# A change to a kernel

A Trainium2 kernel in raw Bass. Each change is traced through the code before it is run; then its result is given, and at the end why.

## The inputs

From the reference program:

~~~python
D_MODEL = 1024
BATCH = 1
SEQ = 256
DEPTH = 2
CHUNK = 64
D_PLE = 256
N_EVEN = (DEPTH + 1) // 2
N_ODD = DEPTH // 2
D_FF = 2816
A_HEADS = 8
A_KV_HEADS = 2
A_GROUP = A_HEADS // A_KV_HEADS
A_HEAD_DIM = 64
A_WIDTH = A_HEADS * A_HEAD_DIM
A_KV_WIDTH = A_KV_HEADS * A_HEAD_DIM
A_WINDOW = 128
A_PREV_CHUNKS = A_WINDOW // CHUNK
B_WIDTH = 512
B_BLOCKS = 8
B_BLOCK = B_WIDTH // B_BLOCKS
B_CONV = 4
RG_C = 8.0
AB_PROJ = A_WIDTH + 2 * A_KV_WIDTH + 2 * B_WIDTH
C_HEADS = 8
C_HEAD_DIM = 128
C_WIDTH = C_HEADS * C_HEAD_DIM
C_CONV = 4
C_PROJ = 4 * C_WIDTH + 2 * C_HEADS
DN_ALPHA = (2.0 * DEPTH) ** 0.25
DN_BETA = (8.0 * DEPTH) ** -0.25
LN_EPS = 1e-5
NORM_EPS = 1e-6
NEG = -1e30
GRID_W = 64
CTX_LEN = 256
HEAD_DIM = 64
A_GROUP_2 = A_HEADS // A_KV_HEADS
B_HEADS = 8
NA_ROWS = 8
NA_COLS = 16
Q_BLOCK = 128
ROPE_THETA = 10000.0
MLA_HEADS = 16
MLA_Q_LORA = 768
MLA_KV_LORA = 256
MLA_NOPE_DIM = 64
MLA_ROPE_DIM = 32
MLA_V_DIM = 64
CONV_WIDTH = 3
N_MOD = 6
EPS = 1e-6
def setup_inputs(seed=0):
    out = dict(first_inputs(seed))
    for name, value in second_inputs(seed + 1).items():
        if name != "x":
            out[name + "_2"] = value
    return out
def setup_inputs(seed=0):
    import zlib
    import numpy as np
    out = dict(_drawn_inputs(seed))
    spreads = {}
    factors = {'ple_bg': 8.0,
     'a_sinks': 8.0,
     'b_conv_b': 5.25,
     'b_ba': 8.0,
     'b_bx': 8.0,
     'c_norm_g': 8.0,
     'ctx_2': 5.83,
     'l0_q_gain_2': 8.0,
     'l0_k_gain_2': 8.0,
     'l0_rpb_2': 27.446,
     'l0_ln1_b_2': 2.795,
     'l0_conv_b_2': 8.0,
     'l0_ln2_b_2': 2.795,
     'l1_cq_gain_2': 8.0,
     'l1_ckv_gain_2': 8.0,
     'l1_w_uq_2': 5.629,
     'l1_ln1_b_2': 2.929,
     'l1_conv_b_2': 36.611,
     'l1_ln2_b_2': 2.867}
    for name, (base, spread) in spreads.items():
        noise = np.random.default_rng([zlib.crc32(name.encode()), seed]).standard_normal(out[name].shape)
        drawn = base * np.exp(spread * noise) if base else spread * noise
        out[name] = jnp.asarray(drawn.astype(out[name].dtype))
    for name, factor in factors.items():
        out[name] = (out[name] * factor).astype(out[name].dtype)
    return out
~~~

## The kernel

This version passes the check below. Parts that the changes do not touch are left out, as marked.

~~~python
from contextlib import ExitStack
import numpy as np
import concourse.bass as bass
from concourse import mybir
F32 = mybir.dt.float32
F32R = mybir.dt.float32r
ACT = mybir.ActivationFunctionType
ALU = mybir.AluOpType
AX = mybir.AxisListType
P = 128
D = 1024
KC = D // P
T = 256
# ... lines 14 to 35 left out
    ROW[_name] = _n
    _n += _count
N_ROWS = _n
PARAMS = (
    [(f"ln_{v}{i}{k}", KC) for i in range(2) for k in range(3) for v in "gb"]
    + [(f"ple_b{i}", KC) for i in range(2)]
    + [("sink", HEADS), ("b_cw", 16), ("b_cb", 4), ("b_ba", 4), ("b_bx", 4), ("b_lam", 4)]
    + [("c_cw", 96), ("c_alog", 1), ("c_dt", 1), ("c_ng", 1), ("cond", 16), ("ada_b0", 48), ("ada_b1", 48)]
    + [("q_gain", 1), ("k_gain", 1), ("cq_gain", 6), ("ckv_gain", 2)]
    + [(f"l{i}_ln{k}{v}", KC) for i in range(2) for k in (1, 2) for v in "gb"]
    + [(f"l{i}_cw", 3 * NT) for i in range(2)] + [(f"l{i}_cb", NT) for i in range(2)]
)
PCOL = {}
_n = 0
for _name, _count in PARAMS:
    PCOL[_name] = _n
    _n += _count
# ... lines 53 to 59 stand in the diff
    CCOL[_name] = _n
    _n += _count
N_CCOL = _n
RING = 5
SECTIONS = [("ada", 5), ("ffn1_0", 33), ("ada", 3), ("ab_in", 7), ("alibi", 2), ("ab_out", 4), ("ada", 3),
            ("ffn2_0", 33), ("ada", 3), ("ple_p_0", 1), ("ple_g_0", 4), ("ffn1_1", 33), ("ada", 3), ("c_in", 17),
            ("ada", 25), ("c_out", 4), ("ada", 3), ("ffn2_1", 33), ("ada", 3), ("ple_p_1", 1), ("ple_g_1", 4),
            ("l0_in", 9), ("rpb", 2), ("l0_out", 4), ("l0_ffn", 33), ("l0_ffn", 33),
            ("l1_in", 5), ("l1_uq", 6), ("l1_ukv", 2), ("l1_out", 4), ("l1_ffn", 33)]
FFNS = ["ffn1_0", "ffn2_0", "ffn1_1", "ffn2_1", "l0_x", "l0_c", "l1"]
RAW = {"ab_in": {2: 3}, "ple_p_0": {0: 8}, "c_in": {16: 1}, "ple_p_1": {0: 8},
       "l0_in": {0: 2, 1: 2, 2: 5, 3: 2, 4: 2, 5: 2, 6: 2, 7: 4, 8: 4}, "l0_out": {0: 2, 1: 2, 2: 2, 3: 2},
       "l1_in": {0: 2, 1: 2, 2: 2, 3: 2, 4: 1}, "l1_uq": dict.fromkeys(range(6), 2), "l1_ukv": {0: 8, 1: 8},
       "l1_out": dict.fromkeys(range(4), 2)}
SPLIT = {"ab_in": [0, 1, 3, 4, 5, 6], "ab_out": [0, 1, 2, 3], "ple_g_0": [0, 1, 2, 3], "ple_g_1": [0, 1, 2, 3],
         "c_in": list(range(16)), "c_out": [0, 1, 2, 3]}
# ... lines 76 to 79 left out
ADA_BANK = [0, 1, 2, 3, 5] + [6, 7, 3] * 4 + [6, 7, 5] + [6, 7] * 11 + [6, 7, 3] * 2
# ... lines 81 to 125 left out
ZIN = {k: i + 1 for i, k in enumerate(["ffn1_0", "ab", "ffn2_0", "ffn1_1", "c", "ffn2_1", "even", "l0_x", "l0_c",
# ... lines 127 to 142 left out
def build_program(nc, wstream, params, consts, xin, cin, pin, wab, out):
    with ExitStack() as top:
        pe, act, dve, pool, sp = nc.tensor, nc.scalar, nc.vector, nc.gpsimd, nc.sync
        sem = lambda name: top.enter_context(nc.semaphore(name))
        place = [-(-nc.sbuf_base // 32) * 32]
        def put(name, shape, dtype=F32, over=None):
            size = 4 * int(np.prod(shape))
            if over is None:
                at = place[0]
                place[0] += -(-size // 32) * 32
                assert place[0] <= nc.sbuf_usable_end, (name, place[0], nc.sbuf_usable_end)
            else:
                base, off = over
                at, room = spots[base]
                assert off + size <= room, (name, off, size, room)
                at += off
            spots[name] = (at, size)
            return nc.alloc_sbuf_tensor_at(name, [P] + list(shape), dtype, offset=at)
        spots = {}
        ring = put("ring", [RING, SLOT])
        X = put("X", [2, KC, T])
        Z = put("Z", [2, KC, T])
        H = put("H", [2, KC, T])
        big = put("big", [17408])
        wh = put("wh", [NB, KC, P], F32R, ("big", 0))
        wl = put("wl", [NB, KC, P], F32R, ("big", 24576))
        xs = put("xs", [KC, 2, T], F32R, ("big", 49152))
        hh = put("hh", [2, T], F32R, ("big", 65536))
        hl = put("hl", [2, T], F32R, ("big", 67584))
        PT_ = put("PT_", [2, 2, T])
        PV = put("PV", [N_PCOL])
        CN = put("CN", [N_CCOL])
        MOD = put("MOD", [2, 48, 2])
        rstd = put("rstd", [2 * T])
        lnv = put("lnv", [2 * T])
        hsc = put("hsc", [3, 4, T])
# ... lines 179 to 185 stand in the diff
        def const(name):
            return CN[:, CCOL[name]:CCOL[name] + dict(CONSTS)[name]]
        def pcol(name, i=0, n=1):
            return PV[:, PCOL[name] + i:PCOL[name] + i + n]
        ident, mean, ones = const("ident"), const("mean"), const("ones")
        flat = lambda buf, k: buf[:, 2 * k:2 * k + 2, :].rearrange("p a n -> p (a n)")
        row = lambda b: ps[:, b, 0:T]
        four = lambda b: ps[:, b, :].rearrange("p (u n) -> p u n", u=4)
        in_params, in_x, in_consts, in_p, in_ctx, in_wab, out_done = (
            sem(n) for n in ("in_params", "in_x", "in_consts", "in_p", "in_ctx", "in_wab", "out_done"))
        slot_loaded = [sem(f"slot_loaded{i}") for i in range(RING)]
        rows_written = [sem(f"rows_written{i}") for i in range(4)]
        high_part, low_part = sem("high_part_done"), sem("low_part_done")
        proj_done, raw_done = sem("proj_tile_done"), sem("raw_tile_done")
        gate_up_done, down_done = sem("gate_up_done"), sem("down_done")
        ada_done, ada_copied = sem("ada_slot_done"), sem("ada_copied")
        x_high, x_low = sem("x_high_done"), sem("x_low_done")
        silu_done, hidden_done = sem("silu_done"), sem("hidden_done")
# ... lines 204 to 209 left out
        modulated, mod_ready, mod_rows = sem("modulated"), sem("mod_ready"), sem("mod_transposed")
        cond_ready = sem("cond_ready")
# ... lines 212 to 218 left out
        def vdone(ins):
            count_v[0] += 1
            ins.then_inc(in_order_v, 1)
            dve.wait_ge(in_order_v, count_v[0])
# ... lines 223 to 245 left out
        def act_xhigh(src):
            for c in range(0, KC, 2):
                act.activation(xs[:, c:c + 2, 0, :], src[:, c:c + 2, :], ACT.Copy).then_inc(x_high, 1)
        def dve_xlow(name, src):
            k = 4 * XSPLITS.index(name)
            for q in range(4):
                c = slice(2 * q, 2 * q + 2)
                dve.wait_ge(x_high, k + q + 1)
                dve.tensor_tensor(xs[:, c, 1, :], src[:, c, :], xs[:, c, 0, :].bitcast(F32),
# ... lines 255 to 261 left out
                pe.matmul(row(b), wh[:, w, c, :], xs[:, c, 0, :], start=(c == 0), stop=False)
                pe.matmul(row(b), wl[:, w, c, :], xs[:, c, 0, :], start=False, stop=False)
                mm = pe.matmul(row(b), wh[:, w, c, :], xs[:, c, 1, :], start=False, stop=(c == KC - 1))
            mm.then_inc(proj_done, 1)
        def tile_done(i):
            name, value = TAKEN[i]
            return signal[name], value
        ada = {"mm": 0, "copied": 0}
        def pe_ada(n):
            for _ in range(n):
                a, c = divmod(ada["mm"], KC)
                ada["mm"] += 1
                b = ADA_BANK[a]
                if a == 0 and c == 0:
                    pe.wait_ge(cond_ready, 1)
                if c == 0:
                    pe.wait_ge(*loaded(ADA_AT[a]))
# ... lines 279 to 286 stand in the diff
            while KC * (ada["copied"] + 1) <= mms:
                a = ada["copied"]
                ada["copied"] += 1
# ... lines 290 to 310 stand in the diff
                vdone(dve.tensor_tensor(MOD[:, layer, :, :], ps[:, layer, 0:96].rearrange("p (t j) -> p t j", j=2),
                                        pcol(f"ada_b{layer}", 0, 48).unsqueeze(2).broadcast_to([P, 48, 2]), ALU.add))
                for part in (1, 4):
                    m = MOD[:, layer, 8 * part:8 * part + 8, :]
                    dve.tensor_scalar(m, m, 1.0, None, ALU.add).then_inc(mod_ready, 1)
        def pe_layer_norm(name, halves, fill=(0, 0)):
            i, N = LNS.index(name), T * halves
            z = lambda c: Z[:, 0, c, :] if halves == 1 else Z[:, :, c, :]
            h = lambda c: H[:, 0, c, :] if halves == 1 else H[:, :, c, :]
            for c in range(KC):
                pe.wait_ge(z_done, Z0[name] + (2 * c + 2 if name == "l0_1" else c + 1))
                mm = pe.matmul(ps[:, 4, 0:N], mean, z(c), start=(c == 0), stop=(c == KC - 1))
            mm.then_inc(mean_done, 1)
            pe_ada(fill[0])
            for c in range(KC):
                pe.wait_ge(squared, 4 * i + c // 2 + 1)
                mm = pe.matmul(ps[:, 5, 0:N], mean, h(c), start=(c == 0), stop=(c == KC - 1))
            mm.then_inc(var_done, 1)
            pe_ada(fill[1])
        def pairs(buf, halves, q):
            return buf[:, 0, 2 * q:2 * q + 2, :] if halves == 1 else buf[:, :, 2 * q:2 * q + 2, :]
        def spread(row_, halves):
            if halves == 1:
                return row_.unsqueeze(1).broadcast_to([P, 2, T])
            return row_.rearrange("p (j n) -> p j n", j=2).unsqueeze(2).broadcast_to([P, 2, 2, T])
        def dve_layer_norm(name, halves, eps):
# ... lines 337 to 342 left out
            dve.tensor_scalar(rstd[:, 0:N], ps[:, 5, 0:N], eps, None, ALU.add).then_inc(var_eps, 1)
            dve.wait_ge(rstd_done, i + 1)
            for q in range(4):
                z = pairs(Z, halves, q)
                dve.tensor_tensor(z, z, spread(rstd[:, 0:N], halves), ALU.mult).then_inc(z_normed, 1)
        def act_layer_norm(name, halves, g, b, ada_mms=0):
# ... lines 349 to 354 left out
            act.activation(lnv[:, 0:N], rstd[:, 0:N], ACT.Ln).then_inc(ln_done, 1)
            act.wait_ge(ln_done, i + 1)
            act.activation(rstd[:, 0:N], lnv[:, 0:N], ACT.Exp, scale=-0.5).then_inc(rstd_done, 1)
            for c in range(KC):
# ... lines 359 to 361 left out
                act.activation(x, z, ACT.Identity, scale=pcol(g, c), bias=pcol(b, c)).then_inc(x_done, 1)
# ... lines 363 to 367 left out
        def pe_ffn(f, name):
            i0 = TILE0[name]
            def three(out, wi, x_hi, x_lo, c, start):
                w = wi % NB
                pe.matmul(out, wh[:, w, c, :], x_hi, start=start, stop=False, skip_group_check=True)
                pe.matmul(out, wl[:, w, c, :], x_hi, start=False, stop=False, skip_group_check=True)
                return pe.matmul(out, wh[:, w, c, :], x_lo, start=False, stop=True, skip_group_check=True)
# ... lines 375 to 395 left out
        def act_ffn(f, name, half, src, conv=None):
# ... lines 397 to 399 left out
            act_xhigh(src)
            def hidden(t):
                n, k, gate = NT * f + t, t % 4, ps[:, 4 + t % 4, 0:T]
                act.wait_ge(gate_up_done, n + 1)
                if conv is None:
                    act.activation(sg[:, k, :], gate, ACT.Silu).then_inc(silu_done, 1)
                else:
                    v = NT * (f - 4) + t
                    act.activation(cg[:, k, :], gate, ACT.Identity, scale=pcol(f"l{conv}_cw", NT + t),
                                   bias=pcol(f"l{conv}_cb", t)).then_inc(conv_mid, 1)
                    act.wait_ge(conv_side, 2 * v + 2)
                    act.activation(sg[:, k, :], cg[:, k, :], ACT.Silu).then_inc(silu_done, 1)
# ... lines 412 to 425 left out
        def dve_ffn(f, name, half, src, coef, conv=None):
            i0 = TILE0[name]
            dve_xlow(name, src)
            def hidden(t):
                n, k = NT * f + t, t % 4
                gate, up = ps[:, 4 + k, 0:T], ps[:, 4 + k, T:2 * T]
                if conv is not None:
                    v = NT * (f - 4) + t
                    dve.wait_ge(conv_mid, v + 1)
                    dve.scalar_tensor_tensor(cg[:, k, 1:T], gate[:, 0:T - 1], pcol(f"l{conv}_cw", t), cg[:, k, 1:T],
                                             ALU.mult, ALU.add).then_inc(conv_side, 1)
                    dve.wait_ge(conv_side, 2 * v + 1)
                    dve.scalar_tensor_tensor(cg[:, k, 0:T - 1], gate[:, 1:T], pcol(f"l{conv}_cw", 2 * NT + t),
                                             cg[:, k, 0:T - 1], ALU.mult, ALU.add).then_inc(conv_side, 1)
# ... lines 440 to 457 left out
            for c in range(KC):
                y, z = ps[:, c // 2, (c % 2) * T:(c % 2 + 1) * T], Z[:, half, c, :]
                dve.scalar_tensor_tensor(z, y, coef(c), z, ALU.mult, ALU.add).then_inc(z_done, 1)
# ... lines 461 to 478 left out
        def dve_softplus(use, src, sign, dst, tmp, tmp2):
            vdone(dve.tensor_scalar(dst, src, sign, None, ALU.mult))
            vdone(dve.tensor_scalar(tmp, dst, -1.0, None, ALU.mult))
            dve.tensor_tensor(tmp, tmp, dst, ALU.min).then_inc(sp_v, 1)
            dve.wait_ge(sp_a, 2 * use + 1)
            dve.tensor_scalar(tmp2, tmp2, 1.0, None, ALU.add).then_inc(sp_v, 1)
            dve.wait_ge(sp_a, 2 * use + 2)
            vdone(dve.tensor_scalar(dst, dst, 0.0, None, ALU.max))
            vdone(dve.tensor_tensor(dst, dst, tmp, ALU.add))
# ... lines 488 to 496 left out
        def pe_attention(A):
# ... lines 498 to 500 left out
            for i in range(n + 3):
# ... lines 502 to 506 left out
                if 0 <= j < n:
# ... lines 508 to 511 left out
                    for k in range(4):
                        mm = pe.transpose(ps[:, b, k * P:(k + 1) * P], pb[j % 3][:, k * P:(k + 1) * P], ident)
                    mm.then_inc(transposed, 1)
                j = i - 3
                if 0 <= j < n:
# ... lines 517 to 520 left out
                    for g in range(G):
                        half, blocks = A["halves"](j)[g], 4 // G
                        for k in range(blocks):
                            blk = g * blocks + k
                            mm = pe.matmul(ps[64 * half:64 * half + 64, b, 0:P], A["v"](j, k, g),
                                           pt[j % 3][:, blk * P:(blk + 1) * P], start=(k == 0), stop=(k == blocks - 1),
                                           skip_group_check=True)
                    mm.then_inc(valued, 1)
                    outs += A["end"](j)
        def dve_attention(A, beside=()):
            n, G, base = A["n"], A["G"], ATT0[A["name"]]
            K, outs = 512 // G, 0
            for i in range(n + 3):
                j = i - 1
                if 0 <= j < n:
                    den, rd, es = (att_small[:, j % 3, 2 * m:2 * m + G] for m in (1, 2, 3))
                    dve.wait_ge(exped, base + j + 1)
                    if A["sink"]:
                        vdone(dve.tensor_tensor(den, den, es, ALU.add))
                    vdone(dve.reciprocal(rd, den))
# ... lines 541 to 544 left out
                if i < n:
# ... lines 546 to 549 left out
                    if A["sink"]:
                        vdone(top_)
# ... lines 552 to 586 left out
        ab_q, ab_k, ab_v = (put(n, s, over=("free", o)) for n, s, o in
                            (("ab_q", [4, T], 0), ("ab_k", [T], 4096), ("ab_v", [2, P], 5120)))
        ab_w = put("ab_w", [8, P], over=("free", 6144))
        ab_cols = put("ab_cols", [40], over=("free", 10240))
        ab_y = put("ab_y", [8, T], over=("X", 8192))
        ab_xb, ab_bg = put("ab_xb", [4, T], over=("Z", 8192)), put("ab_bg", [4, T], over=("Z", 12288))
        ab_tr, ab_ti = put("ab_tr", [4, T], over=("H", 8192)), put("ab_ti", [4, T], over=("H", 12288))
        ab_bx = put("ab_bx", [4, T + 3], over=("H", 0))
        ab_la, ab_a, ab_m1 = (put(n, [4, T], over=("hsc", 4096 * i)) for i, n in enumerate(("ab_la", "ab_a", "ab_m1")))
# ... lines 596 to 603 left out
        def ab_scores(i, banks):
# ... lines 605 to 608 left out
            for g in range(2):
                r, o = slice(64 * g, 64 * g + 64), ps[:, banks[g], 0:T]
                pe.matmul(o, ab_q[r, h, qt * P:(qt + 1) * P], ab_k[r, :], start=True, stop=False)
                mm = pe.matmul(o, ident, slot(n)[:, (2 * h + g) * T:(2 * h + g + 1) * T], start=False, stop=True)
            return mm
        att_ab = dict(name="ab", n=8, G=2, scores=ab_scores, halves=lambda i: (0, 1), new=lambda i: True,
                      end=lambda i: True, sink=lambda i: [pcol("sink", 2 * (i % 4) + g) for g in range(2)],
# ... lines 616 to 693 left out
        def dve_mixer_ab():
# ... lines 695 to 707 left out
            dve.tensor_scalar(ab_nsink, pcol("sink", 0, 8), -1.0, None, ALU.mult).then_inc(*lru_v("nsink"))
            dve.wait_ge(*lru_v.at("nsink"))
            def gate_columns():
                dve.tensor_scalar(ab_hba, pcol("b_ba", 0, 4), 0.5, None, ALU.mult)
                dve.tensor_scalar(ab_hbx, pcol("b_bx", 0, 4), 0.5, None, ALU.mult)
                dve_softplus(0, pcol("b_lam", 0, 4), -1.0, ab_sp, ab_e1, ab_e2)
                dve.tensor_scalar(ab_c4, ab_sp, -4.0, None, ALU.mult).then_inc(*lru_v("c4"))
            def convolve(t):
                xt = ab_xb[:, t, :]
                vdone(dve.tensor_scalar(xt, ab_bx[:, t, 0:T], pcol("b_cw", t), pcol("b_cb", t), ALU.mult, ALU.add))
                for tap in range(1, 4):
                    s = dve.scalar_tensor_tensor(xt, ab_bx[:, t, tap:tap + T], pcol("b_cw", tap * 4 + t), xt,
                                                 ALU.mult, ALU.add)
                    if tap < 3:
                        vdone(s)
                    elif t == 3:
                        s.then_inc(*lru_v("conv"))
            def gelu_cubic():
                z = ab_y[:, 4:8, :]
                dve.wait_ge(*lru_a.at("square"))
                vdone(dve.tensor_scalar(z, z, 0.044715, 1.0, ALU.mult, ALU.add))
                dve.tensor_tensor(z, z, ab_bg[:, :, :], ALU.mult).then_inc(*lru_v("cubic"))
            def gelu_last():
                dve.wait_ge(*lru_a.at("tanh"))
                dve.scalar_tensor_tensor(ab_bg[:, :, :], ab_y[:, 4:8, :], 1.0, ab_bg[:, :, :],
                                         ALU.add, ALU.mult).then_inc(*lru_v("gelu"))
            dve_attention(att_ab, [gate_columns, lambda: convolve(0), lambda: convolve(1), gelu_cubic,
                                   lambda: convolve(2), lambda: None, lambda: convolve(3), gelu_last])
            for t in range(4):
                dve.wait_ge(*lru_a.at(("gate", t)))
                s = dve.tensor_scalar(ab_la[:, t, :], ab_tr[:, t, :], 1.0, ab_c4[:, t:t + 1], ALU.add, ALU.mult)
# ... lines 739 to 741 left out
            vdone(dve.tensor_scalar(m1, tr, -1.0, 1.0, ALU.mult, ALU.add))
            vdone(dve.reciprocal(la, m1))
            dve.scalar_tensor_tensor(m1, tr, -2.0, la, ALU.mult, ALU.mult).then_inc(*lru_v("ratio"))
            dve.wait_ge(*lru_a.at("root"))
            vdone(dve.scalar_tensor_tensor(m1, ti, 1.0, ab_xb[:, :, :], ALU.add, ALU.mult))
            vdone(dve.scalar_tensor_tensor(m1, m1, 0.5, la, ALU.mult, ALU.mult))
            for t in range(4):
                s = dve.tensor_tensor_scan(ab_tr[:, t, :], ab_a[:, t, :], ab_m1[:, t, :], 0.0, ALU.mult, ALU.add)
            vdone(s)
# ... lines 751 to 760 left out
        def dve_add_branch(section, name, t, halves, coef):
# ... lines 762 to 767 left out
            for j in range(halves):
                z = Z[:, j, t, :]
                dve.scalar_tensor_tensor(z, ps[:, t % 4, j * T:(j + 1) * T], coef(j), z, ALU.mult,
                                         ALU.add).then_inc(z_done, 1)
        ple_pp, ple_th = (put(n, [8, T], over=(b, 8192)) for n, b in (("ple_pp", "X"), ("ple_th", "Z")))
        ple_hb = put("ple_hb", [2, 8], over=("free", 0))
# ... lines 774 to 785 left out
        def act_ple(i, after):
            t0 = TILE0[f"ple_g_{i}"]
            act.wait_ge(*x_normed(after))
# ... lines 789 to 798 left out
        def dve_ple(i):
            t0 = TILE0[f"ple_g_{i}"]
            dve.tensor_scalar(ple_hb[:, i, :], pcol(f"ple_b{i}", 0, 8), 0.5, None, ALU.mult).then_inc(ple_bias, 1)
# ... lines 802 to 807 left out
            for t in range(8):
                dve.wait_ge(ple_gate, 8 * i + t + 1)
                dve.scalar_tensor_tensor(ple_th[:, t, :], ple_th[:, t, :], 1.0, ple_pp[:, t, :], ALU.add,
                                         ALU.mult).then_inc(ple_sum, 1)
            for t in range(8):
                dve.wait_ge(ple_sum, 8 * i + t + 1)
                dve.scalar_tensor_tensor(X[:, 0, t, :], ple_th[:, t, :], 0.5, X[:, 0, t, :], ALU.mult,
                                         ALU.add).then_inc(x_ple, 1)
        c_q, c_k, c_v = (put(n, [8, T], over=(b, 8192)) for n, b in (("c_q", "X"), ("c_k", "Z"), ("c_v", "H")))
        c_z = put("c_z", [8, T], over=("free", 0))
        c_raw = put("c_raw", [4, T + 3], over=("free", 8192))
        c_tcol = put("c_tcol", [8, 8], over=("free", 12352))
        c_gl = put("c_gl", [8, 4], over=("free", 12608))
        c_small = put("c_small", [8], over=("free", 12736))
        Kd, KB, VB, attnT, Y = (put("c_" + n, [8, 2, P], over=("big", 8192 * i))
                                for i, n in enumerate(("Kd", "KB", "VB", "attnT", "Y")))
        nWT, kbT = KB, H[:, 0]
        c_qg = put("c_qg", [8, T], over=("big", 40960))
        c_sq, c_rn = put("c_sq", [8, T], over=("big", 49152)), put("c_rn", [8, T], over=("big", 57344))
        E, eD, LT, L, P0, P1, PT0, PT1 = (put("c_" + n, [4, P], over=("big", 49152 + 2048 * i)) for i, n in
                                          enumerate(("E", "eD", "LT", "L", "P0", "P1", "PT0", "PT1")))
        Pm, PTm = (P0, P1), (PT0, PT1)
        Tm, Ym = put("c_T", [4, P], over=("hsc", 8192)), put("c_Ym", [4, P], over=("hsc", 10240))
        S, vn = put("c_S", [8, P], over=("big", 49152)), put("c_vn", [8, P], over=("big", 53248))
        c_rn2 = put("c_rn2", [8, T], over=("X", 8192))
        R = lambda i: (hT, sg)[i // 4][0:8, i % 4, :]
        col = lambda j, half, h: c_tcol[:, 2 * j + half, h:h + 1]
        wide = lambda m: m.unsqueeze(1).broadcast_to([P, 4, P])
# ... lines 836 to 868 left out
        def act_rms(use, src, sq, rn, scale):
            for k in range(4):
                if use:
                    act.wait_ge(rms_sum, 4 * use - 4 + k + 1)
                act.activation(flat(sq, k), flat(src, k), ACT.Square, scale=scale).then_inc(rms_sq, 1)
# ... lines 874 to 879 left out
        def dve_rms(use, rn, apply):
            if use:
                dve.wait_ge(rms_ap, 4 * use)
            for k in range(4):
                dve.wait_ge(rms_sum, 4 * use + k + 1)
                dve.tensor_scalar(flat(rn, k), ps[:, k, :], 1e-6, None, ALU.add).then_inc(rms_eps, 1)
# ... lines 886 to 888 left out
        def pe_mixer_c():
# ... lines 890 to 908 left out
            for j, r in enumerate((1, 0, 5, 4)):
                for half in range(2):
                    at = (2 * j + half) * 8
                    mm = pe.transpose(ps[:, 1, at:at + 8], R(r)[:, half * P:(half + 1) * P], ident[0:8, 0:8])
# ... lines 913 to 919 left out
            sel = lambda h: ident[0:8, h:h + 1].broadcast_to([8, P])
# ... lines 921 to 925 left out
            for h in range(8):
# ... lines 927 to 930 left out
                for half in range(2):
                    ts_ = slice(half * P, (half + 1) * P)
                    pe.transpose(ps[:, b, ts_], c_k[:, h, ts_], ident)
                    mm = pe.transpose(ps[:, b + 1, ts_], c_v[:, h, ts_], ident)
# ... lines 935 to 947 left out
            for g in G4:
# ... lines 949 to 953 left out
                pe.matmul(ps[:, next_bank(), :], const("after"), E[:, :, :].rearrange("p u n -> p (u n)"), start=True,
# ... lines 955 to 960 left out
                for u in range(4):
                    mm = pe.transpose(ps[:, b, u * P:(u + 1) * P], LT[:, u, :], ident)
# ... lines 963 to 992 left out
            for n, (c, g) in enumerate(scan):
# ... lines 994 to 1022 left out
        def act_mixer_c():
# ... lines 1024 to 1029 left out
            def silu(t):
                act.wait_ge(c_conv, t + 1)
                qkv = (c_q, c_k, c_v)[t // 8][:, t % 8, :]
                act.activation(qkv, qkv, ACT.Silu).then_inc(*c_in_a(f"silu{t}"))
# ... lines 1034 to 1044 left out
            for t in range(8):
# ... lines 1046 to 1048 left out
                act.activation(c_z[:, t, :], row(t % 4), ACT.Silu).then_inc(*c_in_a(f"z{t}"))
            act.wait_ge(*raw_tile("c_in", 0))
            act.activation(R(0), ps[0:8, 0, 0:T], ACT.Tanh, scale=0.5).then_inc(*c_gate_a("tanh"))
            act.activation(c_small[0:8, 0:1], PV[0:8, PCOL["c_alog"]:PCOL["c_alog"] + 1],
# ... lines 1053 to 1093 left out
            for n, (c, g) in enumerate(scan):
# ... lines 1095 to 1111 left out
        def dve_mixer_c():
# ... lines 1113 to 1117 left out
            for t in range(24):
# ... lines 1119 to 1121 left out
                vdone(dve.tensor_scalar(qkv, raw[:, 0:T], pcol("c_cw", t), None, ALU.mult))
                for tap in range(1, 4):
                    s = dve.scalar_tensor_tensor(qkv, raw[:, tap:tap + T], pcol("c_cw", 24 * tap + t), qkv, ALU.mult,
                                                 ALU.add)
                    if tap < 3:
                        vdone(s)
# ... lines 1128 to 1131 left out
            dve.tensor_scalar(R(0), R(0), 1.0, 0.5, ALU.add, ALU.mult).then_inc(*c_gate_v("beta"))
            dve.tensor_scalar(R(2), ps[0:8, 0, T:2 * T], PV[0:8, PCOL["c_dt"]:PCOL["c_dt"] + 1], None,
                              ALU.add).then_inc(*c_gate_v("dt"))
# ... lines 1135 to 1138 left out
            vdone(dve.memset(R(7), 1.0))
            dve.wait_ge(*c_gate_v.at("g"))
            for c in range(4):
                cs = slice(c * CH, (c + 1) * CH)
                s = dve.tensor_tensor_scan(R(2)[:, cs], R(7)[:, cs], R(1)[:, cs], 0.0, ALU.mult, ALU.add)
# ... lines 1144 to 1155 left out
            for use, (buf, scale) in enumerate(((c_q, P ** -0.5), (c_k, 1.0))):
# ... lines 1157 to 1173 left out
            for g in G4:
# ... lines 1175 to 1177 left out
                for u in range(4):
                    e = dve.tensor_scalar(E[:, u, :], const("upto"), col(0, u % 2, 2 * g + u // 2), None, ALU.mult)
                e.then_inc(*c_ve(("E", g)))
                dve.wait_ge(*c_ac.at(("eD", g)))
                dve.tensor_tensor(eD[:, :, :], eD[:, :, :], wide(const("upto")), ALU.mult).then_inc(*c_ve(("eD", g)))
# ... lines 1183 to 1187 left out
                vdone(dve.tensor_tensor(LT[:, :, :], got(3), eD[:, :, :], ALU.mult))
                dve.tensor_tensor(LT[:, :, :], LT[:, :, :], wide(const("before")), ALU.mult).then_inc(*c_ve(("LT", g)))
                dve.wait_ge(*c_ac.at(("L", g)))
                dve.wait_ge(*c_ve.at(("LT", g)))
                dve.scalar_tensor_tensor(Pm[0][:, :, :], L[:, :, :], -1.0, wide(const("in16")), ALU.mult, ALU.mult)
                vdone(dve.scalar_tensor_tensor(PTm[0][:, :, :], LT[:, :, :], -1.0, wide(const("in16")), ALU.mult,
                                               ALU.mult))
                dve.tensor_tensor(Tm[:, :, :], Pm[0][:, :, :], wide(ident), ALU.add)
                dve.tensor_tensor(Ym[:, :, :], PTm[0][:, :, :], wide(ident), ALU.add).then_inc(*c_ve(("TY", g)))
                for k in range(3):
# ... lines 1198 to 1201 left out
                    dve.tensor_tensor(Tm[:, :, :], Tm[:, :, :], got(7 + 4 * k), ALU.add)
                    dve.tensor_tensor(Ym[:, :, :], Ym[:, :, :], got(8 + 4 * k), ALU.add).then_inc(*c_ve((f"TY{k}", g)))
                for m, mask, first in (("a", "in32", 17), ("b", "in64", 21)):
                    dve.tensor_tensor(Pm[0][:, :, :], L[:, :, :], wide(const(mask)), ALU.mult)
                    dve.tensor_tensor(PTm[0][:, :, :], LT[:, :, :], wide(const(mask)),
# ... lines 1207 to 1220 left out
            for n, (c, g) in enumerate(scan):
# ... lines 1222 to 1225 left out
                for j in G4:
# ... lines 1227 to 1229 left out
                    else:
                        s = dve.scalar_tensor_tensor(S[:, h, :], S[:, h, :], c_gl[:, h, c:c + 1], new, ALU.mult, ALU.add)
                s.then_inc(*c_scan_v((c, g)))
            def gated(k, r):
                pair = flat(c_v, k)
                vdone(dve.scalar_tensor_tensor(pair, pair, pcol("c_ng"), r, ALU.mult, ALU.mult))
                return dve.tensor_tensor(pair, pair, flat(c_z, k), ALU.mult)
            dve_rms(2, c_rn2, gated)
            dve_xlow("c2", c_v)
            for t in range(4):
                dve_low(TILE0["c_out"] + t)
            for t in range(8):
                dve_add_branch("c_out", "c", t, 1, lambda j: 1.0)
                if t + 4 < 8:
                    dve_low(TILE0["c_out"] + t + 4)
        e_qA, e_qB, e_kB, e_vB = (put("e_" + n, s, over=("big", 8192 * i)) for i, (n, s) in enumerate(
            (("qA", [4, 2 * T]), ("qB", [4, 2 * T]), ("kB", [4, 2 * T]), ("vB", [4, 512]))))
        e_y = put("e_y", [8, 2 * T], over=("big", 32768))
        e_kA, e_vA = put("e_kA", [2 * T], over=("free", 0)), put("e_vA", [4, P], over=("free", 2048))
        e_sq, e_rn = put("e_sq", [2, 2 * T], over=("free", 4096)), put("e_rn", [2, 2 * T], over=("free", 8192))
        e_tmp = put("e_tmp", [T], over=("free", 12288))
        e_sq_a, e_rs_a = sem("e_squared"), sem("e_rsqrt")
        e_ms_p, e_eps_v, e_ln_a, e_norm_v = sem("e_mean_square"), sem("e_eps"), sem("e_log"), sem("e_normed")
        e_rot_p, e_rope_v = sem("e_rotated"), sem("e_roped")
        e_out = Steps(sem("e_copied"), [f"vA{t}" for t in range(4)] + [f"{n}{t}" for n in ("qB", "kB") for t in range(4)]
                      + [f"vB{s}{t}" for s in range(2) for t in range(4)])
        def dve_modulate(layer, part, halves):
            for j in halves:
                for c in range(KC):
                    s = dve.tensor_scalar(H[:, j, c, :], X[:, j, c, :], MOD[:, layer, 8 * (part + 1) + c, j:j + 1],
                                          MOD[:, layer, 8 * part + c, j:j + 1], ALU.mult, ALU.add)
            s.then_inc(modulated, 1)
        def dve_rope(q, rotated, cos, sin, tmp, done):
            vdone(dve.tensor_tensor(tmp, rotated, sin, ALU.mult))
            vdone(dve.tensor_tensor(q, q, cos, ALU.mult))
            dve.tensor_tensor(q, q, tmp, ALU.add).then_inc(done, 1)
        E_Q = [(lambda t=t: e_qA[:, t, :]) for t in range(4)] + [lambda: e_kA[:, :]]
        def e_unit(i):
            return i // 16, (i // 8) % 2, (i // 2) % 4, i % 2
        def e_scores(i, banks):
# ... lines 1270 to 1276 left out
            if kind:
                m = 2 * h + g
                mm = pe.matmul(o[:, 0:T], ident, slot(n)[:, m * T:(m + 1) * T], start=False, stop=True,
                               skip_group_check=True)
            return mm
        att_e = dict(name="e", n=32, G=1, scores=e_scores, halves=lambda i: (i % 2,), new=lambda i: i % 2 == 0,
# ... lines 1283 to 1294 left out
        att_f = dict(name="f", n=16, G=2, scores=f_scores, halves=lambda i: (0, 1), new=lambda i: True,
# ... lines 1296 to 1299 left out
        def pe_even_mixer():
            pe.wait_ge(modulated, 1)
            src = lambda c: H[:, :, c, :]
            lhs = lambda c, tt: H[:, tt // 2, c, (tt % 2) * P:(tt % 2 + 1) * P]
            def mean_square(u):
# ... lines 1305 to 1307 left out
                pe.matmul(ps[:, 4 + u % 2, :], const("mean64"), e_sq[:, u % 2, :], start=True, stop=True).then_inc(e_ms_p, 1)
# ... lines 1309 to 1312 left out
            for t in range(2):
                pe_raw_tiles("l0_in", t, 2, KC, src, 2 * T, lambda k: bank(2 * t + k))
# ... lines 1315 to 1317 left out
            pe_raw_tiles("l0_in", 2, 1, KC, src, 2 * T, lambda k: bank(4))
# ... lines 1319 to 1327 left out
            for t in range(5):
# ... lines 1329 to 1334 left out
                pe.matmul(ps[:, 4 + t % 2, 0:T], const("rot"), q, start=True, stop=True).then_inc(e_rot_p, 1)
# ... lines 1336 to 1341 left out
            pe_raw_tiles("l0_in", 3, 8, KC, src, 2 * T, bank_B)
# ... lines 1343 to 1392 left out
        def dve_even_mixer():
# ... lines 1394 to 1397 left out
            for u in range(5):
# ... lines 1399 to 1401 left out
                dve.tensor_scalar(e_rn[:, u % 2, :], ps[:, 4 + u % 2, :], 1e-6, None, ALU.add).then_inc(e_eps_v, 1)
                dve.wait_ge(e_rs_a, u + 1)
                dst, tile, rn = E_Q[u](), ps[:, u % 4, :], e_rn[:, u % 2, :]
                if u < 4:
                    vdone(dve.scalar_tensor_tensor(dst, tile, pcol("q_gain"), rn, ALU.mult, ALU.mult))
                    dve.tensor_scalar(dst, dst, 0.125, None, ALU.mult).then_inc(e_norm_v, 1)
                else:
                    dve.scalar_tensor_tensor(dst, tile, pcol("k_gain"), rn, ALU.mult, ALU.mult).then_inc(e_norm_v, 1)
            dve.wait_ge(e_norm_v, 5)
            for t in range(5):
# ... lines 1412 to 1414 left out
                dve_rope(E_Q[t]()[:, 0:T], ps[:, 4 + t % 2, 0:T], const("cosA"), const("sinA"), e_tmp[:, :], e_rope_v)
            dve_attention(att_e)
            dve_attention(att_f)
            for t in range(8):
                dve_add_branch("l0_out", "l0_1", t, 2, lambda j: MOD[:, 0, 16 + t, j:j + 1])
        m_q, m_k = put("m_q", [MLA_H, T], over=("big", 0)), put("m_k", [MLA_H, 2 * T], over=("big", 16384))
        m_v = put("m_v", [4, MLA_H * 64], over=("big", 49152))
        m_y = put("m_y", [8, T], over=("X", 8192))
# ... lines 1423 to 1425 left out
        m_kr, m_qr, m_tmp = (put(n, s, over=("free", o)) for n, s, o in
# ... lines 1427 to 1438 left out
        att_m = dict(name="m", n=32, G=1, scores=m_scores, halves=lambda i: (i % 2,), new=lambda i: i % 2 == 0,
# ... lines 1440 to 1442 left out
        def pe_odd_mixer():
# ... lines 1444 to 1461 left out
            pe.matmul(ps[0:ROPE, 6, 0:T], const("rot")[0:ROPE, 0:ROPE], m_kr[0:ROPE, 0:T], start=True,
# ... lines 1463 to 1475 left out
            for t in range(4):
                pe.wait_ge(*m_a.at(f"qr{t}"))
                pe.matmul(ps[:, 4 + t, 0:T], const("rot"), m_qr[:, t, :], start=True, stop=True).then_inc(*m_p(f"qrot{t}"))
# ... lines 1479 to 1545 left out
        def dve_odd_mixer():
            dve.wait_ge(*x_normed("l0_2"))
            dve_modulate(1, 0, (0, 1))
            for i, (name, dst, N, n, gain) in enumerate((("cq", m_cq, T, 6, "cq_gain"),
                                                         ("ckv", m_ckv, 2 * T, 2, "ckv_gain"))):
                dve.wait_ge(*m_p.at(f"sum{i}"))
                dve.tensor_scalar(m_rq[:, i, 0:N], ps[:, 4 + i, 0:N], 1.0 / (n * P), 1e-6, ALU.mult,
                                  ALU.add).then_inc(*m_v_(f"eps{i}"))
                dve.wait_ge(*m_a.at(f"rs{i}"))
                for c in range(n):
                    s = dve.scalar_tensor_tensor(dst[:, c, :], dst[:, c, :], pcol(gain, c), m_rq[:, i, 0:N], ALU.mult,
# ... lines 1557 to 1560 left out
            vdone(dve.tensor_tensor(m_tmp[0:ROPE, :], ps[0:ROPE, 6, 0:T], const("sinM")[0:ROPE, :], ALU.mult))
            dve.tensor_tensor(kr, kr, const("cosM")[0:ROPE, :], ALU.mult).then_inc(*m_v_("krot"))
            dve.wait_ge(*m_v_.at("krot"))
            dve.tensor_tensor(kr, kr, m_tmp[0:ROPE, :], ALU.add).then_inc(*m_v_("k_rope"))
            dve.wait_ge(*m_v_.at("k_rope"))
            dve.tensor_copy(m_k[NOPE:NOPE + ROPE, :, :],
                            m_kr[0:ROPE, :].unsqueeze(1).broadcast_to([ROPE, MLA_H, 2 * T])).then_inc(*m_v_("k_spread"))
# ... lines 1568 to 1571 left out
            for t in range(4):
                dve.wait_ge(*m_p.at(f"qrot{t}"))
                vdone(dve.tensor_tensor(m_tmp[:, :], ps[:, 4 + t, 0:T], const("sinM"), ALU.mult))
                vdone(dve.tensor_tensor(m_qr[:, t, :], m_qr[:, t, :], const("cosM"), ALU.mult))
                dve.tensor_tensor(m_qr[:, t, :], m_qr[:, t, :], m_tmp[:, :], ALU.add).then_inc(*m_v_(f"qrope{t}"))
# ... lines 1577 to 1584 left out
            for t in range(8):
                dve_add_branch("l1_out", "l1_1", t, 1, lambda j: MOD[:, 1, 16 + t, 0:1])
# ... lines 1587 to 1596 left out
                pe_layer_norm(("ab", "c")[i], 1, fill)
                pe_ffn(2 * i + 1, f"ffn2_{i}")
                pe_layer_norm(f"ffn2_{i}", 1, fill)
                pe_ple(i)
            pe_adaln()
            pe_even_mixer()
            pe_layer_norm("l0_1", 2)
            pe_ffn(4, "l0_x")
            pe_ffn(5, "l0_c")
            pe_layer_norm("l0_2", 2)
            pe_odd_mixer()
            pe_layer_norm("l1_1", 1)
            pe_ffn(6, "l1")
            pe_layer_norm("l1_2", 1)
        def act_program():
            for s, dst, src in ((in_params, PV[:, :], params), (in_x, X[:, 0, :, :], xin), (in_consts, CN[:, :], consts),
                                (in_p, PT_[:, :, :, :], pin)):
                act.dma_start(dst, src).then_inc(s, 16)
            act.wait_ge(in_params, 16)
            act.activation(cond[:, :, :], pcol("cond", 0, 16).rearrange("p (c j) -> p c j", j=2),
                           ACT.Silu).then_inc(cond_ready, 1)
            act_ada(40)
            act.wait_ge(in_x, 16)
            act_ffn(0, "ffn1_0", 0, X[:, 0])
            act_layer_norm("ffn1_0", 1, "ln_g00", "ln_b00", 64)
            act_mixer_ab()
            act_layer_norm("ab", 1, "ln_g01", "ln_b01", 88)
            act.wait_ge(*x_normed("ab"))
            act_ffn(1, "ffn2_0", 0, X[:, 0])
            act_layer_norm("ffn2_0", 1, "ln_g02", "ln_b02", 112)
            act_ple(0, "ffn2_0")
            act.wait_ge(x_ple, 8)
            act_ffn(2, "ffn1_1", 0, X[:, 0])
            act_layer_norm("ffn1_1", 1, "ln_g10", "ln_b10", 136)
            act_mixer_c()
            act_layer_norm("c", 1, "ln_g11", "ln_b11", 360)
            act.wait_ge(*x_normed("c"))
            act_ffn(3, "ffn2_1", 0, X[:, 0])
            act_layer_norm("ffn2_1", 1, "ln_g12", "ln_b12", 384)
            act_ple(1, "ffn2_1")
# ... lines 1637 to 1649 left out
        def dve_program():
# ... lines 1651 to 1667 left out
            dve_adaln()
# ... lines 1669 to 1672 left out
            dve_ffn(4, "l0_x", 0, H[:, 0], lambda c: MOD[:, 0, 40 + c, 0:1], conv=0)
            dve_ffn(5, "l0_c", 1, H[:, 1], lambda c: MOD[:, 0, 40 + c, 1:2], conv=0)
# ... lines 1675 to 1679 left out
            dve_ffn(6, "l1", 0, H[:, 0], lambda c: MOD[:, 1, 40 + c, 0:1], conv=1)
# ... lines 1681 to 1683 left out
        def sp_program():
            for n, r in enumerate(LOADS):
# ... lines 1686 to 1688 left out
                src = wstream[bass.ds(r, 1), :, :].rearrange("a p n -> p (a n)")
                sp.dma_start(slot(n), src).then_inc(slot_loaded[n % RING], 16)
# ... lines 1691 to 1698 left out
def _features(w):
    return w.reshape(w.shape[0] // P, P, w.shape[1]).transpose(1, 0, 2)
def _slots(dst, w, width):
    f = _features(w)
    for j in range(0, w.shape[1], width):
        part = f[:, :, j:j + width].reshape(P, -1)
        dst[j // width, :, 0:part.shape[1]] = part
# ... lines 1706 to 1719 left out
def _neighbourhood(rpb):
    q, k = np.arange(T)[:, None], np.arange(T)[None, :]
    start = np.clip(q % 64 - 8, 0, 48)
    inside = (k % 64 >= start) & (k % 64 < start + 16)
    rows, cols = k // 64 - q // 64 + 7, np.where(inside, k % 64 - q % 64 + 15, 31)
    padded = np.concatenate([rpb, np.full(rpb.shape[:2] + (1,), NEG, rpb.dtype)], axis=2)
    b = padded[:, rows, cols]
    return b.reshape(HEADS, 2, P, T).transpose(1, 2, 0, 3).reshape(2, P, HEADS * T)
def _rope_tables(dim, copies):
    pos = np.arange(T)
    rows, cols = (pos // 64).astype(np.float32), (pos % 64).astype(np.float32)
    axis = dim // 2
    inv = (np.float32(10000.0) ** (-np.arange(0, axis, 2, dtype=np.float32) / np.float32(axis))).astype(np.float32)
    ang = np.concatenate([rows[:, None] * inv, cols[:, None] * inv], axis=-1)
    ang = np.tile(np.repeat(ang, 2, axis=1).T, (copies, 1))
    return np.cos(ang), np.sin(ang)
# ... lines 1736 to 1742 stand in the diff
    put("mean", np.full((P, P), 1.0 / D))
    put("ones", np.ones((P, P)))
    put("mean64", same(64) / 64.0)
    rot = np.zeros((P, P))
    even = np.arange(0, P, 2)
    rot[even + 1, even], rot[even, even + 1] = -1.0, 1.0
    put("rot", rot)
    for names, dim in ((("cosA", "sinA"), 64), (("cosM", "sinM"), ROPE)):
        for name, table in zip(names, _rope_tables(dim, P // dim)):
            put(name, table)
    put("after", same(CH) & (a > b))
    put("upto", same(CH) & (a <= b))
    put("before", same(CH) & (a < b))
# ... lines 1756 to 1761 stand in the diff
    def rows(name):
        return w[ROW[name]:ROW[name] + dict(STREAM)[name]]
    for i in range(2):
        _ffn_slots(rows(f"ffn1_{i}"), x["ffn1_wg"][i], x["ffn1_wu"][i], x["ffn1_wd"][i])
        _ffn_slots(rows(f"ffn2_{i}"), x["ffn2_wg"][i], x["ffn2_wu"][i], x["ffn2_wd"][i])
        _slots(rows(f"ple_p_{i}"), x["ple_wp"][i], D)
        _slots(rows(f"ple_g_{i}"), x["ple_wg"][i], 2 * P)
        _slots(rows(f"ada_{i}"), x[f"l{i}_w_ada_2"], 2 * P)
        up = x[f"l{i}_w_up_2"]
        _ffn_slots(rows(f"l{i}_ffn"), up[:, 0:F], up[:, F:2 * F], x[f"l{i}_w_down_2"])
    _slots(rows("ab_in"), x["ab_w_in"][0][:, _pair_heads(1280)], 2 * P)
    rows("alibi")[:] = _alibi()
    _slots(rows("ab_out"), x["ab_w_out"][0][_pair_heads(512)], 2 * P)
    _slots(rows("c_in"), x["c_w_in"][0], 2 * P)
    _slots(rows("c_out"), x["c_w_out"][0], 2 * P)
    _slots(rows("l0_in"), x["l0_w_in_2"][:, _pair_heads(1792)], 2 * P)
# ... lines 1778 to 1789 left out
    def put(name, a):
        a = np.asarray(a).reshape(-1, P).T
        pv[:, PCOL[name]:PCOL[name] + a.shape[1]] = a
    for i in range(2):
# ... lines 1794 to 1797 left out
        put(f"ada_b{i}", x[f"l{i}_b_ada_2"])
# ... lines 1799 to 1811 left out
    pv[0:8, PCOL["c_alog"]] = x["c_a_log"][0]
    pv[0:8, PCOL["c_dt"]] = x["c_dt_bias"][0]
    both = np.stack([x["c_2"][0], x["c_ctx_2"]], axis=-1)
    pv[:, PCOL["cond"]:PCOL["cond"] + 16] = both.reshape(KC, P, 2).transpose(1, 0, 2).reshape(P, 16)
# ... lines 1816 to 1820 left out
    for which, name in enumerate(("b_wa", "b_wx")):
# ... lines 1822 to 1824 left out
    return dict(
        wstream=w, params=pv, consts=_consts(), xin=_features(x["x"][0].T), cin=_features(x["ctx_2"][0].T),
        pin=np.stack([_features(x["p"][i, 0].T) for i in range(2)], axis=1), wab=gates)
def kernel(**inputs):
# ... lines 1829 to 1832 left out
    args = [nc.dram_tensor(k, v.shape, F32, kind="ExternalInput").ap() for k, v in arrays.items()]
    out = nc.dram_tensor("out", [P, KC, T], F32, kind="ExternalOutput").ap()
    build_program(nc, *args, out)
    got = run_bass_kernel_spmd(nc, [arrays], core_ids=[0]).results[0]["out"]
    return got.transpose(2, 1, 0).reshape(1, T, D)
~~~

## The check

Each version is built for the chip and then run in the instruction-level simulator with its race detector on. The run must end, and the outputs must be finite and agree with the reference within bounds. A version can fail by a data race, a semaphore race, a deadlock, NaN or inf, wrong values, a read of memory that it has not written, or a refusal by the build. The simulator fills memory that was never written with NaN and refuses most reads of bytes that still belong to an earlier tile.

## Change 1, to the kernel above

~~~diff
--- before.py
+++ after.py
@@ -53,7 +53,7 @@
 N_PCOL = _n
 CONSTS = [("ident", 128), ("mean", 128), ("ones", 128), ("mean64", 128), ("rot", 128),
           ("cosA", T), ("sinA", T), ("cosM", T), ("sinM", T),
-          ("after", 128), ("upto", 128), ("before", 128), ("in16", 128), ("in32", 128), ("in64", 128)]
+          ("after", 128), ("upto", 128), ("before", 128), ("in16", 128), ("in32", 128), ("in64", 128), ("sum4", 32)]
 CCOL = {}
 _n = 0
 for _name, _count in CONSTS:
@@ -179,7 +179,8 @@
         hT, sg, cg = (put(n, [4, T], over=("hsc", 4096 * i)) for i, n in enumerate(("hT", "sg", "cg")))
         cond = put("cond", [KC, 2])
         ada_stage = put("ada_stage", [4, 2 * P])
-        ada_rows = put("ada_rows", [2, P])
+        ada_rows = [put("ada_rows0", [2, P])] + [put(f"ada_rows{q + 1}", [2, P], over=(b, 1024))
+                                                 for q, b in enumerate(("rstd", "lnv"))]
         att_small = put("att_small", [3, 8])
         free = put("free", [3340])
         ps = top.enter_context(nc.psum_tensor("ps", [P, 8, 512], F32))
@@ -279,8 +280,10 @@
                     if b in ADA_BANK[0:a]:
                         pe.wait_ge(ada_copied, a - ADA_BANK[0:a][::-1].index(b))
                 w = slot(ADA_AT[a]).rearrange("p (c m) -> p c m", c=KC)
-                mm = pe.matmul(ps[0:2, b, 0:2 * P], cond[:, c, :], w[:, c, :], start=(c == 0), stop=(c == KC - 1),
-                               skip_group_check=True)
+                g = c % 4
+                mm = pe.matmul(ps[32 * g:32 * g + 32, b, 0:2 * P],
+                               cond[:, c, :].unsqueeze(1).broadcast_to([P, 16, 2]),
+                               w[:, c, :], start=(c < 4), stop=(c >= 4), skip_group_check=True)
                 if c == KC - 1:
                     mm.then_inc(ada_done, 1)
         def act_ada(mms):
@@ -290,21 +293,25 @@
                 act.wait_ge(ada_done, a + 1)
                 if a >= 4:
                     act.wait_ge(rows_written[a % 4], 32 * (a // 4))
-                act.activation(ada_stage[0:2, a % 4, :], ps[0:2, ADA_BANK[a], 0:2 * P],
+                act.activation(ada_stage[:, a % 4, :], ps[:, ADA_BANK[a], 0:2 * P],
                                ACT.Copy).then_inc(ada_copied, 1)
         def pool_ada():
             for a in range(48):
                 pool.wait_ge(ada_copied, a + 1)
                 for k in range(2):
                     t = 2 * (a % 24) + k
-                    pool.dma_start(ada_rows[2 * t:2 * t + 2, a // 24, :],
-                                   ada_stage[0:2, a % 4, k * P:(k + 1) * P]).then_inc(rows_written[a % 4], 16)
+                    src = ada_stage[:, a % 4, k * P:(k + 1) * P].rearrange("(g i) n -> g i n", g=4)[:, 0:2, :]
+                    pool.dma_start(ada_rows[t // 16][8 * (t % 16):8 * (t % 16) + 8, a // 24, :],
+                                   src).then_inc(rows_written[a % 4], 16)
         def pe_adaln():
             for s in rows_written:
                 pe.wait_ge(s, 32 * 12)
             pe.wait_ge(ple_gate, 16)
             for layer in range(2):
-                pe.transpose(ps[:, layer, 0:96], ada_rows[0:96, layer, :], ident[0:96, 0:96]).then_inc(mod_rows, 1)
+                for q in range(3):
+                    mm = pe.matmul(ps[:, layer, 32 * q:32 * q + 32], ada_rows[q][:, layer, :], const("sum4"),
+                                   start=True, stop=True)
+                mm.then_inc(mod_rows, 1)
         def dve_adaln():
             for layer in range(2):
                 dve.wait_ge(mod_rows, layer + 1)
@@ -1736,7 +1743,8 @@
 def _consts():
     c = np.zeros((P, N_CCOL), np.float32)
     def put(name, a):
-        c[:, CCOL[name]:CCOL[name] + a.shape[1]] = a
+        n = dict(CONSTS)[name]
+        c[:, CCOL[name]:CCOL[name] + n] = a[:, 0:n]
     a, b = np.arange(P)[:, None], np.arange(P)[None, :]
     same = lambda n: a // n == b // n
     put("ident", np.eye(P))
@@ -1756,6 +1764,7 @@
     put("in16", same(16))
     put("in32", same(32) & ~same(16))
     put("in64", same(64) & ~same(32))
+    put("sum4", (a // 8 == b // 2) & (a % 2 == b % 2))
     return c
 def _layout(x):
     w = np.zeros((N_ROWS, P, SLOT), np.float32)
~~~

### Trace

1. The diff, hunk by hunk.
- `CONSTS` gains `("sum4", 32)`, so `CN` grows by 32 columns.
- `ada_rows` becomes three `[2, P]` buffers: one of its own, and two at byte 1024 inside `rstd` and `lnv`.
- `pe_ada` writes quadrant `g = c % 4` of bank `b`, columns 0:256, with a broadcast stationary of 32 columns.
- `act_ada` copies 128 partitions instead of 2.
- `pool_ada` sends eight source rows (4 by 2) to eight destination rows.
- `pe_adaln` runs three matmuls per layer against `sum4` in place of one transpose.
- `_consts`' `put` truncates to the declared width, and `sum4` is filled.

2. Space. `CN` holds 5·128 + 4·256 + 6·128 = 2432 columns before and 2464 after, 9856 bytes, a growth of 128. `ada_rows0` keeps the 1024 bytes of the old buffer. Taking SLOT as 2048 (from the alibi slice `(2h+g+1)*T`) and NT as 22, the bytes are: ring 40960, X/Z/H 49152, big 69632, PT_ 4096, PV 2464, CN 9856, MOD 768, rstd and lnv 4096, hsc 12288, cond 64, ada_stage 4096, ada_rows0 1024, att_small 96, free 13376. The sum is 211968. Against 208 KiB = 212992, 1024 remain for `nc.sbuf_base`, whose value is not printed. No overflow is shown.

3. Do the aliases fit? `rstd` is 512 floats, 2048 bytes; 1024 + 1024 fits exactly, and the same holds for `lnv`. The bytes are columns 256:512. One-half norms use `rstd[:, 0:N]` and `lnv[:, 0:N]` with N = 256, so they stay below. The first norm with N = 512 is `l0_1`, after `pe_adaln`.

4. Can `l0_1` overwrite rows still being read? Its DVE write to `rstd` follows `dve_adaln`, which waits `mod_rows` ≥ 1 and ≥ 2 for layers 0 and 1. Each increment sits on the third matmul of its layer, and the Trainium skill states that matmuls complete in program order. ACT's `lnv` write comes after `var_eps` from that DVE write. This closes; other aliases in left-out lines cannot be checked.

5. The `pe_ada` accumulation. c = 0: g = 0, partitions 0:32, start. c = 3: partitions 96:128, start. c = 4: partitions 0:32 again, no start, accumulates. c = 7: partitions 96:128, then `ada_done`. Does the start at c = 1 erase quadrant 0's bits? The skill clears a bank only on the quadrants written, so four open groups in four quadrants are independent. Every contraction has 128 rows, so no two row tiles compete.

6. Stationary shape: `cond[:, c, :].unsqueeze(1).broadcast_to([P, 16, 2])` gives 32 columns alternating j = 0, 1, and the output is `[32, 256]`. Partition 32g + i therefore holds condition i of partial g. The starts 0, 32, 64 and 96 are legal column tiles. A zero-step stationary also occurs in `sel`. No illegal operand is visible here.

7. ACT copy and bank reuse. All 128 partitions of columns 0:256 are written before `ada_done`, so the wider read has data. The old matmul and copy occupied quadrant 0 of the same banks. The printed other uses of those banks include quadrant 0, except attention's half 1 at partitions 64:128. No `pe_ada` call stands in the printed attention lines. The left-out callers cannot be ruled on.

8. Stage reuse. At a = 4, ACT waits `rows_written[0]` ≥ 32, two DMAs of 16. At a = 47, the wait is 32·11 on semaphore 3. `pe_adaln` waits 32·12 = 384 on each. The totals agree with 12 trips times two DMAs.

9. `sum4` and the destination. t = 0 goes to buffer 0, rows 0:8; t = 17 to buffer 1, rows 8:16; t = 47 to buffer 2, rows 120:128. Row 8u + 2g + i maps under `(a // 8 == b // 2) & (a % 2 == b % 2)` to column 2u + i. Block q begins at 32q, so column 2t + i results, the order `dve_adaln` reads. Truncating `put` to 32 columns keeps b in 0..31. All 128 rows of each buffer have a destination write.

10. Now the source. `ada_stage[:, a % 4, ...].rearrange("(g i) n -> g i n", g=4)[:, 0:2, :]` has dims g: 4, stepping 32 partitions; i: 2, stepping one partition; n: 128. Does the DMA honour the second partition step? The skill's DMA rules say that an SBUF-side pattern whose non-leading dim steps whole partitions builds and runs but mis-addresses: the partition comes from dim 0 only, and later steps run along the same partition. The stated exemption is a destination walked through a shape register; this is a source with fixed slices.

11. Following that at a = 0, k = 0. For i = 0 the read is partitions 0, 32, 64, 96 at the right bytes. For i = 1 the step is one tensor row, 4·256 floats = 4096 bytes, so the read begins 4096 bytes further in the same partitions, past `ada_stage`. The next allocation is `ada_rows0`, layer 0, at partitions 0, 32, 64 and 96. The printed writer of those bytes is `pool_ada`, and this is its first DMA, so rows 32, 64 and 96 are unwritten. No wait supplies them. A simulator that indexes the pattern flat would instead reach partition 32g + 1 and give correct values; which it does is not printed.

12. The shapes `[8, 128]` and `[4, 2, 128]` hold the same 1024 elements in the same order; whether the builder accepts unequal ranks is not shown. In `pe_adaln`, each q starts afresh on disjoint columns with no later accumulation, so cleared bits do no harm.

13. Weighing. Arithmetic, semaphores, PSUM groups and aliases hold where printed. The fault is the source pattern in `pool_ada`: under the chip's addressing its first trip reads beyond the stage into never-written `ada_rows0`, on every schedule. NaN or wrong modulation would follow. The forecast is an unwritten or out-of-bounds read, with real doubt left by the simulator's handling of that step.

Verdict before the run: it reads memory that it has not written, or goes out of bounds (chance of passing: 45 in 100).

### Result

The version was refused by the build.

~~~text
AssertionError: matmul: the stationary operand (lhsT) lowers to [[16, 128], [0, 16], [1, 2]], which must be a [K, M] pattern with exactly one free dimension (got 3 dims including the partition dim); slice or rearrange lhsT so its free dims merge (the compiler back end: "RHS AP can only have one free dimension")
  line 1844, in kernel: build_program(nc, *args, out)
  line 1701, in build_program: pe_program()
  line 1595, in pe_program: pe_ada(40)
  line 284, in pe_ada: mm = pe.matmul(ps[32 * g:32 * g + 32, b, 0:2 * P],
~~~

## Trying a fix

The message gives the stationary operand of the `pe_ada` matmul as `[[16, 128], [0, 16], [1, 2]]`. The 16 in the first pair is the row of `cond`, KC times 2, over 128 partitions. The next pairs are the added broadcast, step 0 count 16, and the two conditions. A step of 0 and a step of 1 cannot merge, so two free dimensions remain where one is allowed. `sel` passes since it has only a zero step. A copied `cond` would need 960 more bytes of a nearly full SBUF. The plain `cond[:, c, :]` needs none: it writes two rows per quadrant, and the ACT copy must then read only those. The source in `pool_ada` also steps partitions in a later dimension, as step 10 found, so it becomes four plain slices with matching counts.

~~~diff
--- before.py
+++ after.py
@@ -282,6 +282,5 @@
                 w = slot(ADA_AT[a]).rearrange("p (c m) -> p c m", c=KC)
                 g = c % 4
-                mm = pe.matmul(ps[32 * g:32 * g + 32, b, 0:2 * P],
-                               cond[:, c, :].unsqueeze(1).broadcast_to([P, 16, 2]),
+                mm = pe.matmul(ps[32 * g:32 * g + 2, b, 0:2 * P], cond[:, c, :],
                                w[:, c, :], start=(c < 4), stop=(c >= 4), skip_group_check=True)
                 if c == KC - 1:
@@ -293,7 +292,9 @@
                 act.wait_ge(ada_done, a + 1)
                 if a >= 4:
-                    act.wait_ge(rows_written[a % 4], 32 * (a // 4))
-                act.activation(ada_stage[:, a % 4, :], ps[:, ADA_BANK[a], 0:2 * P],
-                               ACT.Copy).then_inc(ada_copied, 1)
+                    act.wait_ge(rows_written[a % 4], 128 * (a // 4))
+                for g in range(4):
+                    part = act.activation(ada_stage[32 * g:32 * g + 2, a % 4, :],
+                                          ps[32 * g:32 * g + 2, ADA_BANK[a], 0:2 * P], ACT.Copy)
+                part.then_inc(ada_copied, 1)
         def pool_ada():
             for a in range(48):
@@ -301,10 +302,12 @@
                 for k in range(2):
                     t = 2 * (a % 24) + k
-                    src = ada_stage[:, a % 4, k * P:(k + 1) * P].rearrange("(g i) n -> g i n", g=4)[:, 0:2, :]
-                    pool.dma_start(ada_rows[t // 16][8 * (t % 16):8 * (t % 16) + 8, a // 24, :],
-                                   src).then_inc(rows_written[a % 4], 16)
+                    for g in range(4):
+                        at = 8 * (t % 16) + 2 * g
+                        pool.dma_start(ada_rows[t // 16][at:at + 2, a // 24, :],
+                                       ada_stage[32 * g:32 * g + 2, a % 4, k * P:(k + 1) * P]
+                                       ).then_inc(rows_written[a % 4], 16)
         def pe_adaln():
             for s in rows_written:
-                pe.wait_ge(s, 32 * 12)
+                pe.wait_ge(s, 128 * 12)
             pe.wait_ge(ple_gate, 16)
             for layer in range(2):
~~~

The stationary now has one free dimension of two, as before the change. Each trip issues eight DMAs, so 128 per trip and 1536 after twelve trips match the waits. Row 8u + 2g + i is unchanged, so `sum4` still fits, and no buffer grows. Risks are the single increment on the last of four ACT copies, the higher semaphore total, column tiles of two rows, and left-out uses of the aliased bytes. A pass is the likelier end. Chance of passing: 68 in 100.

The patched version passed the check.

The run confirms that the two-column stationary operand builds and that all the new counts agree; the patched version was not run on a chip. It cures the refusal and keeps the four quadrants and `sum4`. It gives up the single ACT copy and the two DMAs per trip, now four copies and eight DMAs. The `pool_ada` source was changed in the same patch, so no run shows that it was a fault by itself.

## Why change 1 failed

The rule is the message's own: the stationary operand is `[K, M]` with exactly one free dimension. Two free dims of two or more elements each merge only where the outer step equals the inner count times the inner step, here 2·1 = 2, and the broadcast's outer step is 0. Before the change the operand was the bare `cond[:, c, :]`, one run of two elements. The assertion comes while the program is being built, so no schedule or data matters.

On a chip. The build refuses this version, so no program exists and nothing reaches a chip.

The trace in hindsight. Step 6 went wrong. It counted 32 columns and called the operand legal because `sel` also uses a zero step, as if a zero step were the only question. But `sel` is `ident[0:8, h:h + 1].broadcast_to([8, P])`, one free dim of step 0 and count 128. Writing both step lists side by side would have shown that they differ in rank and that the new one cannot merge, though the limit of one free dimension itself comes from the message.

Step 13 named the `pool_ada` source as the fault and held the rest to be sound, so it also went wrong. The DMA rule of the Trainium skill that step 10 cites supports the suspicion, but the build stopped in `pe_ada`, so that pattern never ran. The patched version lacks it: each source `ada_stage[32 * g:32 * g + 2, ...]` steps partitions in dim 0 alone.

To carry over. When a change gives a matmul a new view as the stationary operand, broadcast or not, write out its step and count pairs and check that the free dims merge into one; a step-0 repeat outside a run of two or more elements does not.
